# A change to a kernel

A Trainium2 kernel in Tile for eight cores. Each change is traced through the code before it is run; then its result is given, and at the end why.

## The inputs

From the reference program:

~~~python
D_MODEL = 1024
BATCH = 1
SEQ = 2048
DEPTH = 1
CHUNK = 64
MEM_LEN = 256
FOX_HEADS = 8
FOX_HEAD_DIM = 64
FOX_WIDTH = FOX_HEADS * FOX_HEAD_DIM
POOL_WIDTH = D_MODEL - FOX_WIDTH
POOL_WINDOWS = (2, 4, 8, 16)
POOL_GROUPS = len(POOL_WINDOWS)
POOL_GROUP_DIM = POOL_WIDTH // POOL_GROUPS
IN_COLS = 3 * FOX_WIDTH + POOL_WIDTH + FOX_HEADS
MEM_HEADS = 4
MEM_HEAD_DIM = 128
MEM_WIDTH = MEM_HEADS * MEM_HEAD_DIM
D_FF = ((-(-8 * D_MODEL // 3) + 255) // 256) * 256
Q_BLOCK = 128
EPS = 1e-6
kernel_name = "fox_pool_hybrid_encoder"
_drawn_inputs = setup_float32
def setup_float32(seed: int = 0) -> dict:
    key = jax.random.key(0)
    ks = jax.random.split(key, 24)
    f32 = jnp.float32
    D = D_MODEL
    def nrm(k, shape, fan_in):
        return jax.random.normal(k, shape, f32) * (fan_in ** -0.5)
    def gain(k, shape):
        return 1.0 + 0.05 * jax.random.normal(k, shape, f32)
    return {
        "x": jax.random.normal(ks[0], (BATCH, SEQ, D), f32),
        "mem": jax.random.normal(ks[1], (BATCH, MEM_LEN, D), f32),
        "g_mix": gain(ks[2], (DEPTH, D)),
        "w_in": nrm(ks[3], (DEPTH, D, IN_COLS), D),
        "b_forget": 3.0 + 0.5 * jax.random.normal(ks[4], (DEPTH, FOX_HEADS), f32),
        "g_q_fox": gain(ks[5], (DEPTH, FOX_HEAD_DIM)),
        "g_k_fox": gain(ks[6], (DEPTH, FOX_HEAD_DIM)),
        "w_pool": nrm(ks[7], (DEPTH, POOL_GROUPS, POOL_GROUP_DIM, POOL_GROUP_DIM), POOL_GROUP_DIM),
        "pool_scale": gain(ks[8], (DEPTH, POOL_WIDTH)),
        "w_out": nrm(ks[9], (DEPTH, D, D), D),
        "g_mem_q": gain(ks[10], (DEPTH, D)),
        "g_mem_kv": gain(ks[11], (DEPTH, D)),
        "w_mem_q": nrm(ks[12], (DEPTH, D, MEM_WIDTH), D),
        "w_mem_kv": nrm(ks[13], (DEPTH, D, 2 * MEM_WIDTH), D),
        "g_q_mem": gain(ks[14], (DEPTH, MEM_HEAD_DIM)),
        "g_k_mem": gain(ks[15], (DEPTH, MEM_HEAD_DIM)),
        "w_mem_out": nrm(ks[16], (DEPTH, MEM_WIDTH, D), MEM_WIDTH),
        "g_ffn": gain(ks[17], (DEPTH, D)),
        "w_gate_up": nrm(ks[18], (DEPTH, D, 2 * D_FF), D),
        "w_down": nrm(ks[19], (DEPTH, D_FF, D), D_FF),
    }
def setup_float32(seed=0):
    import zlib
    import numpy as np
    out = dict(_drawn_inputs(seed))
    spreads = {}
    factors = {'g_q_fox': 6.075,
     'g_k_fox': 5.966,
     'g_mem_q': 8.0,
     'g_mem_kv': 8.0,
     'g_q_mem': 8.0,
     'g_k_mem': 8.0,
     'g_ffn': 8.0}
    for name, (base, spread) in spreads.items():
        noise = np.random.default_rng([zlib.crc32(name.encode()), seed]).standard_normal(out[name].shape)
        drawn = base * np.exp(spread * noise) if base else spread * noise
        out[name] = __import__('jax').numpy.asarray(drawn.astype(out[name].dtype))
    for name, factor in factors.items():
        out[name] = (out[name] * factor).astype(out[name].dtype)
    return out
def setup_inputs():
    return {k: jnp.asarray(v).astype(jnp.bfloat16) for k, v in setup_float32(0).items()}
~~~

## The kernel

This version passes the check below.

~~~python
import numpy as np
import ml_dtypes
import concourse.bass as bass
import concourse.tile as tile
from concourse import mybir
from concourse.kernels.custom_comms.mesh import (
    tile_mesh_allgather_device,
    tile_mesh_alltoall_device,
)
BF = mybir.dt.bfloat16
HF = mybir.dt.float16
F32 = mybir.dt.float32
ALU = mybir.AluOpType
ACT = mybir.ActivationFunctionType
AX = mybir.AxisListType
GROUPS = [list(range(8))]
EPS = 1e-6
NEG = -1.0e30
FT = 22
def input_shard_spec():
    allc = ("core_a", "core_b", "hbm")
    return {"w_mem_kv": (None, None, allc), "b_forget": (None, allc)}
def _tables():
    bf = ml_dtypes.bfloat16
    i = np.arange(128)
    ident = np.eye(128)
    mask_n = np.where(i[None, :] <= i[:, None], 0.0, NEG)
    mask_t = mask_n.T
    cb = np.concatenate([ident, mask_n, mask_t], axis=1).astype(bf)
    tri = (i[:, None] <= i[None, :]).astype(np.float32)
    cf = np.concatenate([tri, np.ones((128, 128))], axis=1).astype(np.float32)
    band = np.zeros((8, 128, 3, 128))
    for c in range(8):
        w = (2, 4, 8, 16)[c // 2]
        t = i[None, :]
        s = i[:, None]
        inside = (s <= t) & (s > t - w)
        band[c, :, 0] = inside / w - (s == t)
        band[c, :, 1] = (s - 128 > t - w) / w
        band[c, :, 2] = inside / np.minimum(t + 1, w) - (s == t)
    return cb, cf, band.astype(np.float16), ident.astype(np.float16)
def kernel(tc, ins, outs):
    nc = tc.nc
    out = outs[0][0]
    x = ins["x"][0]
    cb_np, cf_np, band_np, id_np = _tables()
    cb_d = nc.inline_tensor(cb_np, name="cb")
    id_d = nc.inline_tensor(id_np, name="idh")
    cf_d = nc.inline_tensor(cf_np, name="cf")
    band_d = nc.inline_tensor(band_np, name="band")
    land = [nc.dram_tensor(f"land{i}", [8 * 128, 1024], BF) for i in range(2)]
    pid = nc.partition_id()
    GU0, T0, R0, W0 = 0, 65536, 90112, 135168
    MQ0, MO0, AA0 = 151552, 159744, 167936
    with (
        tc.tile_pool(name="big", bufs=1) as big,
        tc.tile_pool(name="cst", bufs=1) as cst,
        tc.tile_pool(name="main", bufs=1) as mp,
        tc.tile_pool(name="sm", bufs=3) as sm,
        tc.tile_pool(name="ps", bufs=2, space=bass.MemoryType.PSUM) as ps,
    ):
        nc.scalar.preload_act_table_set("natural_log_exp_and_others")
        def bank(name, tag="m"):
            return ps.tile([128, 512], F32, tag=tag, name=name)
        def tbank(name, dt=HF, tag="m"):
            return ps.tile([128, 1024], dt, tag=tag, name=name)
        winb = big.tile([128, 8, 258], BF, offset=T0 + 18048, name="winb")
        win = big.tile([128, 8, 258], HF, offset=R0 + 10240, name="win")
        w_in = ins["w_in"][0].rearrange("(k p) c -> p k c", p=128)
        cb = cst.tile([128, 3, 128], BF, name="cbt")
        nc.sync.dma_start(out=cb[:], in_=cb_d[:, :].rearrange("p (a b) -> p a b", a=3))
        gr = cst.tile([38, 128], BF, name="gr")
        row = 0
        for nm, n in (("g_mix", 8), ("g_mem_q", 8), ("g_mem_kv", 8), ("g_ffn", 8), ("pool_scale", 4), ("g_q_mem", 1), ("g_k_mem", 1)):
            eng = nc.sync if row == 0 else nc.gpsimd
            eng.dma_start(out=gr[row : row + n, :], in_=ins[nm][0].rearrange("(k p) -> k p", p=128))
            row += n
        for j in range(4):
            nc.scalar.dma_start(
                out=winb[:, :, j * 64 : (j + 1) * 64],
                in_=w_in[:, :, bass.ds(pid * 64 + j * 512, 64)],
            )
        with nc.allow_non_contiguous_dma("forget column"):
            nc.scalar.dma_start(
                out=winb[:, :, 256:257], in_=w_in[:, :, bass.ds(pid + 2048, 1)]
            )
        xT = [big.tile([128, 8, 256], BF, offset=GU0 + 32768 + 4096 * n, name=f"xT{n}") for n in range(8)]
        for n in range(8):
            nc.sync.dma_start_transpose(out=xT[n][:], in_=x[n * 256 : (n + 1) * 256, :])
        gk2 = cst.tile([128, 2, 64], BF, name="gk2")
        nc.gpsimd.dma_start(out=gk2[:, 0, :], in_=ins["g_q_fox"][:, :].to_broadcast([128, 64]))
        nc.gpsimd.dma_start(out=gk2[:, 1, :], in_=ins["g_k_fox"][:, :].to_broadcast([128, 64]))
        identh = cst.tile([128, 128], HF, name="identh")
        nc.gpsimd.dma_start(out=identh[:], in_=id_d[:, :])
        cf = big.tile([128, 256], F32, offset=R0 + 31136, name="cft")
        nc.gpsimd.dma_start(out=cf[:], in_=cf_d[:, :])
        bfg = cst.tile([128, 1], BF, name="bfg")
        with nc.allow_non_contiguous_dma("broadcast scalar"):
            nc.gpsimd.dma_start(out=bfg[:], in_=ins["b_forget"][:, :].to_broadcast([128, 1]))
        band = cst.tile([128, 3, 128], HF, name="bandt")
        nc.gpsimd.dma_start(out=band[:], in_=band_d[bass.ds(pid, 1)].rearrange("o p a b -> p (o a) b"))
        gB = [big.tile([128, 1024], BF, offset=R0 + 32768 + 2048 * n, name=f"gB{n}") for n in range(2)]
        for n, nm in enumerate(("g_mem_q", "g_ffn")):
            nc.gpsimd.dma_start(out=gB[n][:], in_=ins[nm][:, :].to_broadcast([128, 1024]))
        ident, mask_n, mask_t = cb[:, 0, :], cb[:, 1, :], cb[:, 2, :]
        tri, ones = cf[:, 0:128], cf[:, 128:256]
        neg_half = cst.tile([128, 16], F32, name="neg_half")
        nc.vector.memset(neg_half[:], -0.5)
        ones_b = cst.tile([128, 2], BF, name="ones_b")
        nc.vector.memset(ones_b[:], 1.0)
        gt = cst.tile([128, 40], F32, name="gt")
        gp = tbank("gp", BF)
        nc.tensor.transpose(gp[:, 0:8], gr[0:8, :], ident[0:8, 0:8])
        nc.vector.tensor_copy(gt[:, 0:8], gp[:, 0:8])
        for k in range(8):
            nc.vector.tensor_scalar(win[:, k, 0:257], winb[:, k, 0:257], gt[:, k : k + 1], None, op0=ALU.mult)
        gp2 = tbank("gp2", BF)
        nc.tensor.transpose(gp2[:, 0:38], gr[:], ident[0:38, 0:38])
        nc.vector.tensor_copy(gt[:, 8:38], gp2[:, 8:38])
        gfox = cst.tile([128, 64], F32, name="gfox")
        nc.vector.scalar_tensor_tensor(gfox[:], gk2[:, 0, :], 0.125, gk2[:, 1, :], op0=ALU.mult, op1=ALU.mult)
        gmem = cst.tile([128, 1], F32, name="gmem")
        nc.vector.scalar_tensor_tensor(gmem[:], gt[:, 36:37], 128.0 ** -0.5, gt[:, 37:38], op0=ALU.mult, op1=ALU.mult)
        bfg32 = cst.tile([128, 1], F32, name="bfg32")
        nc.vector.tensor_copy(bfg32[:], bfg[:])
        kts, qts, v1s, pzs, qns, kns = [], [], [], [], [], []
        for ch in range(4):
            kts.append(big.tile([128, 512], HF, offset=R0 + 18464 + 1024 * ch, name=f"kt{ch}"))
            qts.append(big.tile([128, 512], HF, offset=AA0 + 1024 * ch, name=f"qt{ch}"))
            v1s.append(big.tile([128, 4, 66], HF, offset=R0 + 22560 + 544 * ch, name=f"v1{ch}"))
            pzs.append(big.tile([128, 4, 128], HF, offset=R0 + 24736 + 1024 * ch, name=f"pz{ch}"))
            qns.append(big.tile([128, 4, 72], HF, offset=R0 + 28832 + 576 * ch, name=f"qn{ch}"))
            nc.gpsimd.memset(v1s[ch][:, :, 64:66], 1.0)
            nc.gpsimd.memset(pzs[ch][:, :, 0:64], 0.0)
            nc.gpsimd.memset(qns[ch][:, :, 64:67], 64.0)
        for n in range(2):
            kns.append(big.tile([128, 4, 72], HF, offset=T0 + 15616 + 576 * n, name=f"kn{n}"))
            nc.gpsimd.memset(kns[n][:, :, 67:69], 64.0)
        cats = [big.tile([128, 128], HF, offset=T0 + 17536 + 256 * n, name=f"cat{n}") for n in range(2)]
        for n in range(2):
            nc.gpsimd.memset(cats[n][:, 64:128], 0.0)
        lsum = cst.tile([128, 16], F32, name="lsum")
        nc.vector.memset(lsum[:], 0.0)
        lsg = cst.tile([128, 16], F32, name="lsg")
        zcur = {}
        def p1_tile(i):
            ch, j = i // 4, i % 4
            if j == 0:
                zcur[ch] = big.tile([128, 4, 264], F32, tag="zs", offset=T0 + 4096, bufs=2, name="zs")
            zs = zcur[ch]
            xi = xT[i // 2][:, :, (i % 2) * 128 : (i % 2 + 1) * 128]
            sq = big.tile([128, 8, 128], BF, offset=T0, bufs=2, tag="sq", name="sq")
            nc.scalar.activation(sq[:], xi, ACT.Square)
            zp = bank("zp")
            for k in range(8):
                nc.tensor.matmul(zp[:, 0:257], lhsT=xi[:, k, :], rhs=win[:, k, 0:257], start=(k == 0), stop=(k == 7))
            for k in range(8):
                nc.tensor.matmul(zp[:, 257:258], lhsT=sq[:, k, :], rhs=ones_b[:, 0:1], start=(k == 0), stop=(k == 7))
            nc.any.tensor_copy(zs[:, j, 0:258], zp[:, 0:258])
        def p1_fin(ch):
            t0 = ch * 4
            zs, kn, qn = zcur[ch], kns[ch % 2], qns[ch]
            qk2 = big.tile([128, 4, 128], F32, tag="qk2", offset=T0 + 12544, name="qk2")
            nc.scalar.activation(qk2[:], zs[:, :, 0:128], ACT.Square)
            st = sm.tile([128, 3, 4], F32, tag="st", name="st")
            ss = sm.tile([128, 4, 2], F32, tag="ssz", name="ssz")
            nc.vector.reduce_sum(ss[:], qk2[:].rearrange("p j (a d) -> p j a d", a=2), axis=AX.X)
            nc.vector.tensor_scalar(st[:, 2, :], zs[:, :, 257], 1.0 / 1024, EPS, op0=ALU.mult, op1=ALU.add)
            em = sm.tile([128, 4], F32, tag="em", name="em")
            nc.vector.tensor_scalar(em[:], st[:, 2, :], EPS, None, op0=ALU.mult)
            for a in range(2):
                nc.vector.scalar_tensor_tensor(st[:, a, :], ss[:, :, a], 1.0 / 64, em[:], op0=ALU.mult, op1=ALU.add)
            rr = sm.tile([128, 3, 4], F32, tag="rr", name="rr")
            nc.gpsimd.tensor_tensor(rr[:].rearrange("p a b -> p (a b)"), st[:].rearrange("p a b -> p (a b)"), neg_half[:, 0:12], op=ALU.pow)
            kf = big.tile([128, 4, 64], F32, tag="kf", offset=T0 + 14592, name="kf")
            nc.gpsimd.tensor_tensor(kf[:], zs[:, :, 64:128], gfox[:].unsqueeze(1).to_broadcast([128, 4, 64]), op=ALU.mult)
            def rb(a):
                return rr[:, a, :].unsqueeze(2).to_broadcast([128, 4, 64])
            fz = sm.tile([128, 4], F32, tag="fz", name="fz")
            nc.vector.tensor_mul(fz[:], zs[:, :, 256], rr[:, 2, :])
            nc.vector.tensor_scalar(fz[:], fz[:], bfg32[:], None, op0=ALU.add)
            nc.vector.tensor_mul(qn[:, :, 0:64], zs[:, :, 0:64], rb(0))
            nc.vector.tensor_mul(kn[:, :, 0:64], kf[:], rb(1))
            fa = sm.tile([128, 4], F32, tag="fa", name="fa")
            nc.vector.scalar_tensor_tensor(fa[:], fz[:], -1.0, fz[:], op0=ALU.mult, op1=ALU.min)
            nc.scalar.activation(fa[:], fa[:], ACT.Exp)
            nc.scalar.activation(fa[:], fa[:], ACT.Ln, bias=1.0)
            nc.vector.scalar_tensor_tensor(lsg[:, t0 : t0 + 4], fz[:], 0.0, fa[:], op0=ALU.min, op1=ALU.subtract)
            for j in range(4):
                i = t0 + j
                if i:
                    nc.vector.tensor_add(lsum[:, i : i + 1], lsum[:, i - 1 : i], lsg[:, i - 1 : i])
            cp = bank("cp")
            nc.tensor.matmul(cp[:, 0:4], lhsT=tri, rhs=lsg[:, t0 : t0 + 4], start=True, stop=False)
            nc.tensor.matmul(cp[:, 0:4], lhsT=ones, rhs=lsum[:, t0 : t0 + 4], start=False, stop=True)
            ncs = sm.tile([128, 4], F32, tag="ncs", name="ncs")
            nc.vector.tensor_scalar(ncs[:], cp[:, 0:4], -1.0 / 64, None, op0=ALU.mult)
            for m in range(3):
                nc.vector.tensor_copy(kn[:, :, 64 + m], ncs[:])
                if m < 2:
                    nc.vector.tensor_sub(ncs[:], ncs[:], kn[:, :, 64 + m])
            kp = tbank("kp")
            for j in range(4):
                nc.tensor.transpose(kp[0:67, 512 + j * 128 : 640 + j * 128], qn[:, j, 0:67], identh[:])
            for j in range(4):
                nc.tensor.transpose(kp[0:69, j * 128 : (j + 1) * 128], kn[:, j, 0:69], identh[:])
            nc.vector.tensor_copy(qts[ch][0:67, :], kp[0:67, 512:1024])
            nc.vector.tensor_copy(kts[ch][0:69, :], kp[0:69, 0:512])
            nc.gpsimd.tensor_tensor(v1s[ch][:, :, 0:64], zs[:, :, 128:192], rb(2), op=ALU.mult)
            nc.gpsimd.tensor_tensor(pzs[ch][:, :, 64:128], zs[:, :, 192:256], rb(2), op=ALU.mult)
        sends, recvs = [], []
        for s in range(2):
            sends.append(big.tile([128, 8, 128], HF, offset=R0 + 14368 + 2048 * s, name=f"send{s}"))
            recvs.append(mp.tile([128, 8, 128], HF, name=f"recv{s}"))
        mxs, q2s, pcs, ops = {}, {}, {}, {}
        def nch(i):
            return i // 4 + 1
        def width(i, c):
            return min(i + 1 - c * 4, 4)
        def pass1(i, c):
            if c == 0:
                mxs[i] = sm.tile([128, 4], F32, tag="mx", name="mx")
            n = width(i, c)
            s1 = bank("s1", "a")
            last = c == nch(i) - 1
            nc.tensor.matmul(s1[:, 0 : n * 128], lhsT=qts[i // 4][0:67, i % 4 * 128 : i % 4 * 128 + 128], rhs=kts[c][0:67, 0 : n * 128], start=True, stop=not last)
            if last:
                nc.tensor.matmul(s1[:, (n - 1) * 128 : n * 128], lhsT=ident, rhs=mask_n, start=False, stop=True)
            nc.vector.reduce_max(mxs[i][:, c : c + 1], s1[:, 0 : n * 128], axis=AX.X)
        def rowmax(i):
            mx = mxs.pop(i)
            qn, j = qns[i // 4], i % 4
            nm = mx[:, 0:1]
            if nch(i) > 1:
                nm = sm.tile([128, 1], F32, tag="nm", name="nm")[:]
                nc.vector.tensor_reduce(nm, mx[:, 0 : nch(i)], axis=AX.X, op=ALU.max)
            nc.vector.tensor_scalar(qn[:, j, 67:68], nm, -1.0 / 64, None, op0=ALU.mult)
            nc.vector.scalar_tensor_tensor(qn[:, j, 68:69], nm, -1.0 / 64, qn[:, j, 67:68], op0=ALU.mult, op1=ALU.subtract)
        def q2(i):
            q2p = tbank("q2p")
            nc.tensor.transpose(q2p[0:69, 0:128], qns[i // 4][:, i % 4, 0:69], identh[:])
            q2s[i] = big.tile([128, 128], HF, tag="q2", offset=T0 + 16768, bufs=3, name="q2")
            nc.vector.tensor_copy(q2s[i][0:69, :], q2p[0:69, 0:128])
        def pass2(i, c):
            n = width(i, c)
            s2 = bank("s2", "b")
            for j in range(n):
                sl = s2[:, j * 128 : (j + 1) * 128]
                diag = c * 4 + j == i
                nc.tensor.matmul(sl, lhsT=kts[c][0:69, j * 128 : (j + 1) * 128], rhs=q2s[i][0:69, :], start=True, stop=not diag)
                if diag:
                    nc.tensor.matmul(sl, lhsT=ident, rhs=mask_t, start=False, stop=True)
            pc = big.tile([128, 512], HF, offset=AA0 + 4096, bufs=3, tag="pc", name="pc")
            nc.scalar.activation(pc[:, 0 : n * 128], s2[:, 0 : n * 128], ACT.Exp)
            pcs[i, c] = pc
        def pv(i, c):
            if c == 0:
                ops[i] = bank("op", "o")
            pc = pcs.pop((i, c))
            for j in range(width(i, c)):
                nc.tensor.matmul(ops[i][:, 0:65], lhsT=pc[:, j * 128 : (j + 1) * 128], rhs=v1s[c][:, j, 0:65], start=(c + j == 0), stop=(c * 4 + j == i))
        def fin(i):
            op, cat = ops.pop(i), cats[i % 2]
            rl = sm.tile([128, 1], F32, tag="rl", name="rl")
            nc.vector.reciprocal(rl[:], op[:, 64:65])
            nc.vector.tensor_scalar(cat[:, 0:64], op[:, 0:64], rl[:], None, op0=ALU.mult)
            cp2 = op[:, 128:256]
            nc.tensor.matmul(cp2, lhsT=pzs[i // 4][:, i % 4, :], rhs=band[:, 2 if i == 0 else 0, :], start=True, stop=False)
            if i:
                nc.tensor.matmul(cp2, lhsT=pzs[(i - 1) // 4][:, (i - 1) % 4, :], rhs=band[:, 1, :], start=False, stop=False)
            nc.tensor.matmul(cp2, lhsT=cat[:], rhs=identh[:], start=False, stop=True)
            nc.any.tensor_copy(sends[i // 8][:, i % 8, :], cp2)
        def attention(i):
            nxt = nch(i + 1) if i < 15 else 0
            for c in range(max(nch(i), nxt)):
                if c < nch(i):
                    pass2(i, c)
                if c < nxt:
                    pass1(i + 1, c)
                if 0 < c <= nch(i):
                    pv(i, c - 1)
            if i < 15:
                rowmax(i + 1)
            if (i, nch(i) - 1) in pcs:
                pv(i, nch(i) - 1)
            if i < 15:
                q2(i + 1)
            fin(i)
        gu = [big.tile([128, 8, 2, 512 if f < 20 else 256], BF, offset=GU0 + f * 4096, name=f"gu{f}") for f in range(0, FT, 4)]
        wc = big.tile([128, 8, 1024], HF, offset=W0, name="wc")
        wop = big.tile([128, 4, 1024], BF, offset=MO0, name="wop")
        wef = big.tile([128, 4, 1024], HF, offset=MQ0, name="wef")
        wpl = big.tile([128, 4, 128], BF, offset=T0 + 22176, name="wpl")
        def load_mid():
            w_out = ins["w_out"][0]
            nc.sync.dma_start(out=wop[:], in_=w_out[512:1024, :].rearrange("(g p) c -> p g c", p=128))
            nc.sync.dma_start(out=wpl[:], in_=ins["w_pool"][0].rearrange("g p d -> p g d"))
            nc.gpsimd.dma_start(out=wc[0:64, :, :], in_=w_out[0:512, :].rearrange("(r p) c -> p r c", p=64))
        def fold_pool():
            tp = tbank("tp", BF)
            for g in range(4):
                nc.tensor.transpose(tp[:, g * 128 : (g + 1) * 128], wpl[:, g, :], ident)
            wps = big.tile([128, 4, 128], HF, offset=T0 + 23200, name="wps")
            for g in range(4):
                nc.vector.tensor_scalar(wps[:, g, :], tp[:, g * 128 : (g + 1) * 128], gt[:, 32 + g : 33 + g], None, op0=ALU.mult)
            for g in range(4):
                for hf in range(2):
                    ep = bank("ep")
                    nc.tensor.matmul(ep[:], lhsT=wps[:, g, :], rhs=wop[:, g, hf * 512 : (hf + 1) * 512], start=True, stop=True)
                    nc.scalar.copy(wef[0:64, g, hf * 512 : (hf + 1) * 512], ep[0:64, :])
                    nc.scalar.copy(wc[64:128, 2 * g + 1, hf * 512 : (hf + 1) * 512], ep[64:128, :])
            nc.sync.dma_start(out=wc[64:128, 0:8:2, :], in_=wef[0:64, :, :])
        kvs = sm.tile([128, 2, 128], HF, tag="kvs", bufs=1, name="kvs")
        kva = big.tile([128, 8, 256], HF, offset=R0 + 38400, name="kva")
        mkt = big.tile([128, 4, 256], HF, offset=R0 + 43008, name="mkt")
        def mem_load():
            wkvb = big.tile([128, 8, 128], BF, offset=R0 + 4096, name="wkvb")
            wkv = big.tile([128, 8, 128], HF, offset=AA0 + 7168, name="wkv")
            nc.sync.dma_start(out=wkvb[:], in_=ins["w_mem_kv"][0].rearrange("(k p) c -> p k c", p=128))
            mts = []
            for m in range(2):
                mt = big.tile([128, 1024], BF, offset=R0 + 2048 * m, name=f"mt{m}")
                nc.sync.dma_start(out=mt[:], in_=ins["mem"][0, m * 128 : (m + 1) * 128, :])
                mts.append(mt)
            return (wkv, wkvb), mts
        def rstd(ss, n, scale, tag):
            t = sm.tile([128, 4], F32, tag=tag + "t", bufs=2, name=tag + "t")
            nc.vector.tensor_scalar(t[:, 0:n], ss, scale, EPS, op0=ALU.mult, op1=ALU.add)
            r = sm.tile([128, 4], F32, tag=tag + "r", bufs=2, name=tag + "r")
            nc.gpsimd.tensor_tensor(r[:, 0:n], t[:, 0:n], neg_half[:, 0:n], op=ALU.pow)
            return r
        def mem_kv(wkv, mts):
            wkv, wkvb = wkv
            for k in range(8):
                nc.gpsimd.tensor_scalar(wkv[:, k, :], wkvb[:, k, :], gt[:, 16 + k : 17 + k], None, op0=ALU.mult)
            mT = big.tile([128, 2, 1024], BF, offset=R0 + 6144, name="mT")
            for m in range(2):
                junk = big.tile([128, 8, 128], BF, tag="sq", bufs=2, offset=T0, name="junk")
                ss = sm.tile([128, 1], F32, tag="ssm", bufs=2, name="ssm")
                nc.scalar.activation(junk[:].rearrange("p a b -> p (a b)"), mts[m][:], ACT.Square, accum_out=ss[:])
                r = rstd(ss[:], 1, 1.0 / 1024, "rm")
                mp_ = tbank("mp_", BF)
                for k in range(8):
                    nc.tensor.transpose(mp_[:, k * 128 : (k + 1) * 128], mts[m][:, k * 128 : (k + 1) * 128], ident)
                nc.vector.tensor_copy(mT[:, m, :], mp_[:])
                zb = bank("zb")
                for k in range(8):
                    nc.tensor.matmul(zb[:, 0:128], lhsT=mT[:, m, k * 128 : (k + 1) * 128], rhs=wkv[:, k, :], start=(k == 0), stop=(k == 7))
                nc.vector.tensor_scalar(kvs[:, m, :], zb[:, 0:128], r[:, 0:1], None, op0=ALU.mult)
            tile_mesh_allgather_device(tc, kva[:], kvs[:].rearrange("p a b -> p (a b)"), "R P F -> S P R F", replica_groups=GROUPS, stream="kv")
        def mem_keys():
            for m in range(2):
                src = kva[:, 0:4, m * 128 : (m + 1) * 128]
                sq = mp.tile([128, 4, 128], F32, tag="p2", bufs=2, name="sqk")
                nc.vector.tensor_mul(sq[:], src, src)
                ss = sm.tile([128, 4], F32, tag="ssk", bufs=2, name="ssk")
                nc.vector.reduce_sum(ss[:], sq[:], axis=AX.X)
                r = rstd(ss[:], 4, 1.0 / 128, "rk")
                mkn = mp.tile([128, 4, 128], HF, tag="m5", bufs=2, name="mkn")
                tp = tbank("tpk")
                for hh in range(4):
                    nc.vector.tensor_scalar(mkn[:, hh, :], src[:, hh, :], r[:, hh : hh + 1], None, op0=ALU.mult)
                    nc.tensor.transpose(tp[:, hh * 128 : (hh + 1) * 128], mkn[:, hh, :], identh[:])
                nc.vector.tensor_scalar(mkt[:, :, m * 128 : (m + 1) * 128], tp[:, 0:512].rearrange("p (h m) -> p h m", h=4), gmem[:], None, op0=ALU.mult)
        wq = big.tile([128, 8, 512], BF, offset=MQ0, name="wq")
        wmo = big.tile([128, 4, 1024], BF, offset=MO0, name="wmo")
        def load_late():
            nc.sync.dma_start(out=wq[:], in_=ins["w_mem_q"][0].rearrange("(k p) c -> p k c", p=128))
            nc.sync.dma_start(out=wmo[:], in_=ins["w_mem_out"][0].rearrange("(k p) c -> p k c", p=128))
        def load_gu():
            src = ins["w_gate_up"][0].rearrange("(k p) c -> p k c", p=128)
            for f in range(0, 22, 4):
                w = min(4, 22 - f) * 128
                for half in range(2):
                    c0 = half * 2816 + f * 128
                    nc.sync.dma_start(out=gu[f // 4][:, :, half, :], in_=src[:, :, c0 : c0 + w])
        wd = [None] * FT
        def load_wd():
            src = ins["w_down"][0].rearrange("(f p) c -> p f c", p=128)
            a = big.tile([128, 16, 1024], BF, offset=R0, name="wda")
            b = big.tile([128, 6, 1024], BF, offset=W0, name="wdb")
            for f in range(0, 16, 4):
                nc.sync.dma_start(out=a[:, f : f + 4, :], in_=src[:, f : f + 4, :])
            nc.sync.dma_start(out=b[:], in_=src[:, 16:22, :])
            for f in range(FT):
                wd[f] = a[:, f, :] if f < 16 else b[:, f - 16, :]
        def norm_T(h, g):
            hn = mp.tile([128, 1024], HF, tag="p2", bufs=2, name="hn")
            ss = sm.tile([128, 1], F32, tag="ssh", bufs=2, name="ssh")
            nc.scalar.activation(hn[:], h[:], ACT.Square, accum_out=ss[:])
            r = rstd(ss[:], 1, 1.0 / 1024, "rh")
            hn2 = mp.tile([128, 1024], HF, tag="hb", bufs=2, name="hn2")
            nc.vector.scalar_tensor_tensor(hn2[:], h[:], r[:, 0:1], g[:], op0=ALU.mult, op1=ALU.mult)
            tp = tbank("tph")
            for k in range(8):
                nc.tensor.transpose(tp[:, k * 128 : (k + 1) * 128], hn2[:, k * 128 : (k + 1) * 128], identh[:])
            hT = mp.tile([128, 8, 128], HF, tag="hT", bufs=2, name="hT")
            nc.vector.tensor_copy(hT[:].rearrange("p a b -> p (a b)"), tp[:])
            return hT
        def chain(s):
            xo = mp.tile([128, 1024], BF, tag="hb", bufs=2, name="xo")
            nc.sync.dma_start(out=xo[:], in_=x[bass.ds(pid * 128 + s * 1024, 128), :])
            h = mp.tile([128, 1024], F32, tag="h", bufs=2, name="h")
            for hf in range(2):
                wo = bank("wo")
                for r in range(8):
                    nc.tensor.matmul(wo[:], lhsT=recvs[s][:, r, :], rhs=wc[:, r, hf * 512 : (hf + 1) * 512], start=(r == 0), stop=(r == 7))
                nc.vector.tensor_add(h[:, hf * 512 : (hf + 1) * 512], wo[:], xo[:, hf * 512 : (hf + 1) * 512])
            hT = norm_T(h, gB[0])
            mq = bank("mq")
            for k in range(8):
                nc.tensor.matmul(mq[:], lhsT=hT[:, k, :], rhs=wq[:, k, :], start=(k == 0), stop=(k == 7))
            sq = mp.tile([128, 4, 128], F32, tag="p2", bufs=2, name="sqq")
            nc.scalar.activation(sq[:].rearrange("p a b -> p (a b)"), mq[:], ACT.Square)
            ss = sm.tile([128, 4], F32, tag="ssq", bufs=2, name="ssq")
            nc.vector.reduce_sum(ss[:], sq[:], axis=AX.X)
            r = rstd(ss[:], 4, 1.0 / 128, "rq")
            mqn = mp.tile([128, 4, 128], HF, tag="m5", bufs=2, name="mqn")
            tp = tbank("tpq")
            for hh in range(4):
                nc.vector.tensor_scalar(mqn[:, hh, :], mq[:, hh * 128 : (hh + 1) * 128], r[:, hh : hh + 1], None, op0=ALU.mult)
                nc.tensor.transpose(tp[:, hh * 128 : (hh + 1) * 128], mqn[:, hh, :], identh[:])
            mqT = mp.tile([128, 4, 128], HF, tag="m5", bufs=2, name="mqT")
            nc.vector.tensor_copy(mqT[:].rearrange("p a b -> p (a b)"), tp[:, 0:512])
            pm = mp.tile([128, 4, 256], HF, tag="p2", bufs=2, name="pm")
            sums = sm.tile([128, 4], F32, tag="sums", bufs=2, name="sums")
            for h2 in range(2):
                sc = bank("sc")
                for u in range(2):
                    nc.tensor.matmul(sc[:, u * 256 : (u + 1) * 256], lhsT=mqT[:, 2 * h2 + u, :], rhs=mkt[:, 2 * h2 + u, :], start=True, stop=True)
                nmx = sm.tile([128, 2], F32, tag="nmx", bufs=2, name="nmx")
                nc.vector.tensor_reduce(nmx[:], sc[:].rearrange("p (u m) -> p u m", u=2), axis=AX.X, op=ALU.max, negate=True)
                for u in range(2):
                    nc.scalar.activation(pm[:, 2 * h2 + u, :], sc[:, u * 256 : (u + 1) * 256], ACT.Exp, bias=nmx[:, u : u + 1], accum_out=sums[:, 2 * h2 + u : 2 * h2 + u + 1])
            rs = sm.tile([128, 4], F32, tag="rs", bufs=2, name="rs")
            nc.vector.reciprocal(rs[:], sums[:])
            tp = tbank("tpp")
            for hh in range(4):
                nc.vector.tensor_scalar(pm[:, hh, :], pm[:, hh, :], rs[:, hh : hh + 1], None, op0=ALU.mult)
                for m in range(2):
                    nc.tensor.transpose(tp[:, (hh * 2 + m) * 128 : (hh * 2 + m + 1) * 128], pm[:, hh, m * 128 : (m + 1) * 128], identh[:])
            pT = mp.tile([128, 8, 128], HF, tag="p2", bufs=2, name="pT")
            nc.vector.tensor_copy(pT[:].rearrange("p a b -> p (a b)"), tp[:])
            mo = bank("mo")
            for hh in range(4):
                for m in range(2):
                    nc.tensor.matmul(mo[:, hh * 128 : (hh + 1) * 128], lhsT=kva[:, 4 + hh, m * 128 : (m + 1) * 128], rhs=pT[:, hh * 2 + m, :], start=(m == 0), stop=(m == 1))
            moT = mp.tile([128, 4, 128], HF, tag="m5", bufs=2, name="moT")
            nc.scalar.copy(moT[:].rearrange("p a b -> p (a b)"), mo[:])
            for hf in range(2):
                wo = bank("wo2")
                for hh in range(4):
                    nc.tensor.matmul(wo[:], lhsT=moT[:, hh, :], rhs=wmo[:, hh, hf * 512 : (hf + 1) * 512], start=(hh == 0), stop=(hh == 3))
                nc.vector.tensor_add(h[:, hf * 512 : (hf + 1) * 512], wo[:], h[:, hf * 512 : (hf + 1) * 512])
            return h, norm_T(h, gB[1])
        def ffn_up(s, hT):
            if s == 0:
                aT = big.tile([128, FT, 128], HF, offset=AA0, name="actA")
            else:
                aT = big.tile([128, FT, 128], HF, offset=R0 + 32768, name="actB")
            for f0 in range(0, FT, 4):
                nf = min(4, FT - f0)
                g, u = bank("fg", "a"), bank("fu", "b")
                for j in range(nf):
                    for half, dst in enumerate((g, u)):
                        for k in range(8):
                            nc.tensor.matmul(dst[:, j * 128 : (j + 1) * 128], lhsT=gu[f0 // 4][:, k, half, j * 128 : (j + 1) * 128], rhs=hT[:, k, :], start=(k == 0), stop=(k == 7))
                w = nf * 128
                th = big.tile([128, 512], F32, tag="th", bufs=2, offset=AA0 + 5632, name="th")
                nc.scalar.activation(th[:, 0:w], g[:, 0:w], ACT.Tanh, scale=0.5)
                tg = big.tile([128, 512], HF, tag="tg", offset=AA0 + 9728, name="tg")
                nc.vector.scalar_tensor_tensor(tg[:, 0:w], th[:, 0:w], 1.0, g[:, 0:w], op0=ALU.add, op1=ALU.mult)
                nc.vector.scalar_tensor_tensor(aT[:, f0 : f0 + nf, :].rearrange("p a b -> p (a b)"), tg[:, 0:w], 0.5, u[:, 0:w], op0=ALU.mult, op1=ALU.mult)
            return aT
        def ffn_down(s, h, aT):
            ot = mp.tile([128, 1024], BF, tag="hb", bufs=2, name="ot")
            for hf in range(2):
                o = bank("fo", "o")
                for f in range(FT):
                    nc.tensor.matmul(o[:], lhsT=aT[:, f, :], rhs=wd[f][:, hf * 512 : (hf + 1) * 512], start=(f == 0), stop=(f == FT - 1))
                nc.vector.tensor_add(ot[:, hf * 512 : (hf + 1) * 512], o[:], h[:, hf * 512 : (hf + 1) * 512])
            tile_mesh_allgather_device(tc, land[s][:, :].rearrange("(r p) c -> p r c", r=8), ot[:], "R P F -> S P R F", replica_groups=GROUPS, stream=f"o{s}")
            nc.sync.dma_start(out=out[s * 1024 : (s + 1) * 1024, :], in_=land[s][:, :])
        for i in range(4):
            p1_tile(i)
        p1_fin(0)
        wkv, mts = mem_load()
        load_mid()
        for i in range(4, 8):
            p1_tile(i)
        p1_fin(1)
        pass1(0, 0)
        rowmax(0)
        q2(0)
        for i in range(8):
            attention(i)
            p1_tile(8 + i)
            if i % 4 == 3:
                p1_fin(2 + i // 4)
        tile_mesh_alltoall_device(tc, recvs[0][:], sends[0][:], replica_groups=GROUPS, stream="a0")
        for i in range(8, 16):
            attention(i)
        tile_mesh_alltoall_device(tc, recvs[1][:], sends[1][:], replica_groups=GROUPS, stream="a1")
        mem_kv(wkv, mts)
        fold_pool()
        load_late()
        load_gu()
        mem_keys()
        hA, hTA = chain(0)
        hB, hTB = chain(1)
        load_wd()
        aA = ffn_up(0, hTA)
        ffn_down(0, hA, aA)
        aB = ffn_up(1, hTB)
        ffn_down(1, hB, aB)
~~~

## The check

Each version is built for the chip and then run in the instruction-level simulator with its race detector on. The run must end, and the outputs must be finite and agree with the reference within bounds. A version can fail by a data race, a semaphore race, a deadlock, NaN or inf, wrong values, a read of memory that it has not written, or a refusal by the build. The simulator fills memory that was never written with NaN and refuses most reads of bytes that still belong to an earlier tile. Tile gives a tile its slot at its first write; tiles of one tag take their slots in the order in which the code first writes them, while other ready work may be reordered; a deadlock over slots is found when the kernel is built. The race detector takes semaphore waits and drains, with what follows from them, as order. Queue order serves between TensorE's matmuls and transposes, except in the row-tile case below; on another engine it does not order a compute instruction's write after an earlier compute instruction's read, whatever the distance. It also counts as data races, when nothing orders them, two engines on one PSUM bank and 32-partition quadrant, reads included; two matmuls from different row tiles of one tiling mode into one bank and quadrant; and two Pool instructions in which different Q7 cores both read or both write the same 16 partitions, the cores being counted from each operand's start partition. A wait on an engine's compute instruction covers its earlier compute instructions. Most reads of SBUF or PSUM bytes last written under another tensor's name are refused, padding included.

## Change 1, to the kernel above

~~~diff
--- before.py
+++ after.py
@@ -121,6 +121,7 @@
         nc.vector.scalar_tensor_tensor(gfox[:], gk2[:, 0, :], 0.125, gk2[:, 1, :], op0=ALU.mult, op1=ALU.mult)
         gmem = cst.tile([128, 1], F32, name="gmem")
         nc.vector.scalar_tensor_tensor(gmem[:], gt[:, 36:37], 128.0 ** -0.5, gt[:, 37:38], op0=ALU.mult, op1=ALU.mult)
+        mark = cst.tile([128, 1], F32, name="mark")
         bfg32 = cst.tile([128, 1], F32, name="bfg32")
         nc.vector.tensor_copy(bfg32[:], bfg[:])
         kts, qts, v1s, pzs, qns, kns = [], [], [], [], [], []
@@ -171,9 +172,10 @@
             for a in range(2):
                 nc.vector.scalar_tensor_tensor(st[:, a, :], ss[:, :, a], 1.0 / 64, em[:], op0=ALU.mult, op1=ALU.add)
             rr = sm.tile([128, 3, 4], F32, tag="rr", name="rr")
-            nc.gpsimd.tensor_tensor(rr[:].rearrange("p a b -> p (a b)"), st[:].rearrange("p a b -> p (a b)"), neg_half[:, 0:12], op=ALU.pow)
+            nc.scalar.activation(st[:], st[:], ACT.Ln)
+            nc.scalar.activation(rr[:], st[:], ACT.Exp, scale=-0.5)
             kf = big.tile([128, 4, 64], F32, tag="kf", offset=T0 + 14592, name="kf")
-            nc.gpsimd.tensor_tensor(kf[:], zs[:, :, 64:128], gfox[:].unsqueeze(1).to_broadcast([128, 4, 64]), op=ALU.mult)
+            nc.vector.tensor_tensor(kf[:], zs[:, :, 64:128], gfox[:].unsqueeze(1).to_broadcast([128, 4, 64]), op=ALU.mult)
             def rb(a):
                 return rr[:, a, :].unsqueeze(2).to_broadcast([128, 4, 64])
             fz = sm.tile([128, 4], F32, tag="fz", name="fz")
@@ -206,8 +208,8 @@
                 nc.tensor.transpose(kp[0:69, j * 128 : (j + 1) * 128], kn[:, j, 0:69], identh[:])
             nc.vector.tensor_copy(qts[ch][0:67, :], kp[0:67, 512:1024])
             nc.vector.tensor_copy(kts[ch][0:69, :], kp[0:69, 0:512])
-            nc.gpsimd.tensor_tensor(v1s[ch][:, :, 0:64], zs[:, :, 128:192], rb(2), op=ALU.mult)
-            nc.gpsimd.tensor_tensor(pzs[ch][:, :, 64:128], zs[:, :, 192:256], rb(2), op=ALU.mult)
+            nc.vector.tensor_tensor(v1s[ch][:, :, 0:64], zs[:, :, 128:192], rb(2), op=ALU.mult)
+            nc.vector.tensor_tensor(pzs[ch][:, :, 64:128], zs[:, :, 192:256], rb(2), op=ALU.mult)
         sends, recvs = [], []
         for s in range(2):
             sends.append(big.tile([128, 8, 128], HF, offset=R0 + 14368 + 2048 * s, name=f"send{s}"))
@@ -286,7 +288,7 @@
             if i < 15:
                 q2(i + 1)
             fin(i)
-        gu = [big.tile([128, 8, 2, 512 if f < 20 else 256], BF, offset=GU0 + f * 4096, name=f"gu{f}") for f in range(0, FT, 4)]
+        gu = {}
         wc = big.tile([128, 8, 1024], HF, offset=W0, name="wc")
         wop = big.tile([128, 4, 1024], BF, offset=MO0, name="wop")
         wef = big.tile([128, 4, 1024], HF, offset=MQ0, name="wef")
@@ -295,7 +297,9 @@
             w_out = ins["w_out"][0]
             nc.sync.dma_start(out=wop[:], in_=w_out[512:1024, :].rearrange("(g p) c -> p g c", p=128))
             nc.sync.dma_start(out=wpl[:], in_=ins["w_pool"][0].rearrange("g p d -> p g d"))
-            nc.gpsimd.dma_start(out=wc[0:64, :, :], in_=w_out[0:512, :].rearrange("(r p) c -> p r c", p=64))
+            late = nc.gpsimd.tensor_copy(mark[:], xT[7][:, 7, 0:1])
+            with tc.issue_after(late.ins):
+                nc.gpsimd.dma_start(out=wc[0:64, :, :], in_=w_out[0:512, :].rearrange("(r p) c -> p r c", p=64))
         def fold_pool():
             tp = tbank("tp", BF)
             for g in range(4):
@@ -323,16 +327,20 @@
                 nc.sync.dma_start(out=mt[:], in_=ins["mem"][0, m * 128 : (m + 1) * 128, :])
                 mts.append(mt)
             return (wkv, wkvb), mts
-        def rstd(ss, n, scale, tag):
+        def rstd(ss, n, scale, tag, pool=False):
             t = sm.tile([128, 4], F32, tag=tag + "t", bufs=2, name=tag + "t")
             nc.vector.tensor_scalar(t[:, 0:n], ss, scale, EPS, op0=ALU.mult, op1=ALU.add)
             r = sm.tile([128, 4], F32, tag=tag + "r", bufs=2, name=tag + "r")
-            nc.gpsimd.tensor_tensor(r[:, 0:n], t[:, 0:n], neg_half[:, 0:n], op=ALU.pow)
+            if pool:
+                nc.gpsimd.tensor_tensor(r[:, 0:n], t[:, 0:n], neg_half[:, 0:n], op=ALU.pow)
+            else:
+                nc.scalar.activation(t[:, 0:n], t[:, 0:n], ACT.Ln)
+                nc.scalar.activation(r[:, 0:n], t[:, 0:n], ACT.Exp, scale=-0.5)
             return r
         def mem_kv(wkv, mts):
             wkv, wkvb = wkv
             for k in range(8):
-                nc.gpsimd.tensor_scalar(wkv[:, k, :], wkvb[:, k, :], gt[:, 16 + k : 17 + k], None, op0=ALU.mult)
+                nc.any.tensor_scalar(wkv[:, k, :], wkvb[:, k, :], gt[:, 16 + k : 17 + k], None, op0=ALU.mult)
             mT = big.tile([128, 2, 1024], BF, offset=R0 + 6144, name="mT")
             for m in range(2):
                 junk = big.tile([128, 8, 128], BF, tag="sq", bufs=2, offset=T0, name="junk")
@@ -367,10 +375,11 @@
         def load_late():
             nc.sync.dma_start(out=wq[:], in_=ins["w_mem_q"][0].rearrange("(k p) c -> p k c", p=128))
             nc.sync.dma_start(out=wmo[:], in_=ins["w_mem_out"][0].rearrange("(k p) c -> p k c", p=128))
-        def load_gu():
+        def load_gu(lo, hi):
             src = ins["w_gate_up"][0].rearrange("(k p) c -> p k c", p=128)
-            for f in range(0, 22, 4):
+            for f in range(lo, hi, 4):
                 w = min(4, 22 - f) * 128
+                gu[f // 4] = big.tile([128, 8, 2, w], BF, offset=GU0 + f * 4096, name=f"gu{f}")
                 for half in range(2):
                     c0 = half * 2816 + f * 128
                     nc.sync.dma_start(out=gu[f // 4][:, :, half, :], in_=src[:, :, c0 : c0 + w])
@@ -384,11 +393,11 @@
             nc.sync.dma_start(out=b[:], in_=src[:, 16:22, :])
             for f in range(FT):
                 wd[f] = a[:, f, :] if f < 16 else b[:, f - 16, :]
-        def norm_T(h, g):
+        def norm_T(h, g, pool):
             hn = mp.tile([128, 1024], HF, tag="p2", bufs=2, name="hn")
             ss = sm.tile([128, 1], F32, tag="ssh", bufs=2, name="ssh")
             nc.scalar.activation(hn[:], h[:], ACT.Square, accum_out=ss[:])
-            r = rstd(ss[:], 1, 1.0 / 1024, "rh")
+            r = rstd(ss[:], 1, 1.0 / 1024, "rh", pool)
             hn2 = mp.tile([128, 1024], HF, tag="hb", bufs=2, name="hn2")
             nc.vector.scalar_tensor_tensor(hn2[:], h[:], r[:, 0:1], g[:], op0=ALU.mult, op1=ALU.mult)
             tp = tbank("tph")
@@ -397,16 +406,21 @@
             hT = mp.tile([128, 8, 128], HF, tag="hT", bufs=2, name="hT")
             nc.vector.tensor_copy(hT[:].rearrange("p a b -> p (a b)"), tp[:])
             return hT
-        def chain(s):
-            xo = mp.tile([128, 1024], BF, tag="hb", bufs=2, name="xo")
+        states = {}
+        def load_res(s):
+            xo = big.tile([128, 1024], BF, offset=R0 + 2048 * s, name=f"xo{s}")
             nc.sync.dma_start(out=xo[:], in_=x[bass.ds(pid * 128 + s * 1024, 128), :])
+            return xo
+        def chain(s, xo):
             h = mp.tile([128, 1024], F32, tag="h", bufs=2, name="h")
             for hf in range(2):
                 wo = bank("wo")
                 for r in range(8):
                     nc.tensor.matmul(wo[:], lhsT=recvs[s][:, r, :], rhs=wc[:, r, hf * 512 : (hf + 1) * 512], start=(r == 0), stop=(r == 7))
                 nc.vector.tensor_add(h[:, hf * 512 : (hf + 1) * 512], wo[:], xo[:, hf * 512 : (hf + 1) * 512])
-            hT = norm_T(h, gB[0])
+            yield
+            hT = norm_T(h, gB[0], s == 1)
+            yield
             mq = bank("mq")
             for k in range(8):
                 nc.tensor.matmul(mq[:], lhsT=hT[:, k, :], rhs=wq[:, k, :], start=(k == 0), stop=(k == 7))
@@ -414,7 +428,7 @@
             nc.scalar.activation(sq[:].rearrange("p a b -> p (a b)"), mq[:], ACT.Square)
             ss = sm.tile([128, 4], F32, tag="ssq", bufs=2, name="ssq")
             nc.vector.reduce_sum(ss[:], sq[:], axis=AX.X)
-            r = rstd(ss[:], 4, 1.0 / 128, "rq")
+            r = rstd(ss[:], 4, 1.0 / 128, "rq", s == 1)
             mqn = mp.tile([128, 4, 128], HF, tag="m5", bufs=2, name="mqn")
             tp = tbank("tpq")
             for hh in range(4):
@@ -422,6 +436,7 @@
                 nc.tensor.transpose(tp[:, hh * 128 : (hh + 1) * 128], mqn[:, hh, :], identh[:])
             mqT = mp.tile([128, 4, 128], HF, tag="m5", bufs=2, name="mqT")
             nc.vector.tensor_copy(mqT[:].rearrange("p a b -> p (a b)"), tp[:, 0:512])
+            yield
             pm = mp.tile([128, 4, 256], HF, tag="p2", bufs=2, name="pm")
             sums = sm.tile([128, 4], F32, tag="sums", bufs=2, name="sums")
             for h2 in range(2):
@@ -441,6 +456,7 @@
                     nc.tensor.transpose(tp[:, (hh * 2 + m) * 128 : (hh * 2 + m + 1) * 128], pm[:, hh, m * 128 : (m + 1) * 128], identh[:])
             pT = mp.tile([128, 8, 128], HF, tag="p2", bufs=2, name="pT")
             nc.vector.tensor_copy(pT[:].rearrange("p a b -> p (a b)"), tp[:])
+            yield
             mo = bank("mo")
             for hh in range(4):
                 for m in range(2):
@@ -452,7 +468,8 @@
                 for hh in range(4):
                     nc.tensor.matmul(wo[:], lhsT=moT[:, hh, :], rhs=wmo[:, hh, hf * 512 : (hf + 1) * 512], start=(hh == 0), stop=(hh == 3))
                 nc.vector.tensor_add(h[:, hf * 512 : (hf + 1) * 512], wo[:], h[:, hf * 512 : (hf + 1) * 512])
-            return h, norm_T(h, gB[1])
+            yield
+            states[s] = h, norm_T(h, gB[1], s == 1)
         def ffn_up(s, hT):
             if s == 0:
                 aT = big.tile([128, FT, 128], HF, offset=AA0, name="actA")
@@ -497,19 +514,29 @@
             p1_tile(8 + i)
             if i % 4 == 3:
                 p1_fin(2 + i // 4)
+            if i == 4:
+                mem_kv(wkv, mts)
+            if i == 6:
+                fold_pool()
+                load_late()
         tile_mesh_alltoall_device(tc, recvs[0][:], sends[0][:], replica_groups=GROUPS, stream="a0")
+        mem_keys()
+        xos = [load_res(0), load_res(1)]
+        chA = chain(0, xos[0])
         for i in range(8, 16):
             attention(i)
+            if i == 8:
+                load_gu(0, 16)
+            else:
+                next(chA, None)
+        for _ in chA:
+            pass
         tile_mesh_alltoall_device(tc, recvs[1][:], sends[1][:], replica_groups=GROUPS, stream="a1")
-        mem_kv(wkv, mts)
-        fold_pool()
-        load_late()
-        load_gu()
-        mem_keys()
-        hA, hTA = chain(0)
-        hB, hTB = chain(1)
+        for _ in chain(1, xos[1]):
+            pass
+        load_gu(16, 22)
         load_wd()
-        aA = ffn_up(0, hTA)
-        ffn_down(0, hA, aA)
-        aB = ffn_up(1, hTB)
-        ffn_down(1, hB, aB)
+        aA = ffn_up(0, states[0][1])
+        ffn_down(0, states[0][0], aA)
+        aB = ffn_up(1, states[1][1])
+        ffn_down(1, states[1][0], aB)
~~~

### Trace

**Step 1. The hunks.**
- New tile `mark` in `cst`, [128,1] F32.
- `p1_fin`: Pool `pow` becomes ScalarE `Ln` on `st` in place, then `Exp` with `scale=-0.5` into `rr`. `kf`, `v1s` and `pzs` products move from Pool to VectorE.
- `gu` becomes a dict, filled in `load_gu(lo, hi)`.
- `load_mid`: a Pool copy of `xT[7]` into `mark`, then the `wc[0:64]` DMA under `issue_after`.
- `rstd` and `norm_T` take a `pool` flag; the `wkv` scaling moves to `nc.any`.
- `xo` leaves tag "hb" for `big` at R0 + 2048·s; `chain` becomes a generator with five yields and a result in `states`.
- Driver: `mem_kv` after i=4, `fold_pool` and `load_late` after i=6, `mem_keys` and both `xo` loads after a0, `chain(0)` between attentions 9..15, `load_gu(0,16)` after attention 8, `load_gu(16,22)` after chain 1.

**Step 2. Rsqrt by Ln and Exp.** Is every element of `st` written before the whole-tile `Ln`? `st[:, 2, :]` is written by one `tensor_scalar`, and `st[:, 0, :]` and `st[:, 1, :]` by the loop over `a`, so all 12 columns are. Each is a mean square plus a positive term, so the logarithm is finite, and exp(-0.5·ln v) equals v to the power -0.5. `rr` is [128,3,4], as `st` is. In `rstd` the three steps all use `0:n`. The preloaded set holds both exp and ln, and the Trainium skill's ScalarE page gives `natural_log_exp_and_others` for that pair; its table error, up to 165 ULP for exp, is tiny beside fp16 operands.

**Step 3. The VectorE products.** `kf` takes two SBUF inputs, `zs` and the broadcast `gfox`, both from partition 0, so no quadrant mismatch arises. `v1s[ch][:, :, 0:64]` and `pzs[ch][:, :, 64:128]` take `rb(2)`, the same form that `nc.vector.tensor_mul(qn...)` uses with `rb(0)`. The remaining columns still come from the Pool memsets, written under the same names. `nc.any.tensor_scalar` for `wkv` may land on VectorE or ScalarE; its scalar `gt[:, 16 + k : 17 + k]` is a per-partition F32 column, which either takes. `gt[:, 8:38]` is written in the setup.

**Step 4. `mark` and `issue_after`.** The copy reads `xT[7][:, 7, 0:1]`, bf16, written by the transposing DMA, and writes F32 in SBUF: legal on Pool. `xT[7]` gains one reader, traced before anything overlays it. The edge runs from the `wc` DMA back to an earlier Pool instruction, so no cycle forms. `mark` has no reader, which costs nothing.

**Step 5. `gu` over `xT`.** `gu8` at 32768 and `gu12` at 49152 each take 8·2·512·2 = 16384 bytes, so they cover 32768..65536, all eight `xT`. The last readers are `p1_tile(15)`, traced at i=7, and the `mark` copy. `load_gu(0, 16)` comes at i=8, so every release needed is of work already traced. `gu0` and `gu4` at 0..32768 overlay nothing. `gu16` is 65536..81920 and `gu20`, width 256, is 81920..90112: over `sq`, `zs`, `qk2`, `kf`, `kn`, `q2`, `cat`, `winb`, `wpl`, `wps`. Those end with attention 15 and `fold_pool`, and `load_gu(16, 22)` stands after both. Keys 0..5 match `gu[f0 // 4]`.

**Step 6. Early `mem_kv`.** Does it overwrite live data during attention? `wkv` is AA0+7168..9216, and `pc` is AA0+4096 with 3·1024 bytes, ending at AA0+7168: they touch without overlap. `mT` is R0+6144..10240, and `win` begins at R0+10240. `kva` is R0+38400..42496, above `gB`, which ends at 36864. `junk` shares tag "sq" with `p1_tile`; it has the same shape, and each user releases it after one pass (junk has no reader at all). The slots circulate.

**Step 7. Early `fold_pool` and `load_late`.** `wef` is at MQ0 and `wop` at MO0; `wq` and `wmo` come over them. `wq` waits for the DMA `in_=wef[0:64, :, :]`, which precedes it in the code. `wpl` starts at T0+22176, exactly where `winb` ends. `wps` ends at T0+24224, inside the 24576 before R0. `wc` partitions 0..63 come from Pool's DMA, 64..127 odd from ScalarE, 64..127 even from the `wef` DMA; `chain(0)` reads them later under the one tile.

**Step 8. `xo`.** `xo0` is R0..2048 and `xo1` R0+2048..4096, exactly over `mt0` and `mt1`. Those are last read in `mem_kv` at i=4; `load_res` runs after i=7. `wda` over R0..R0+32768 waits for `xo1`'s reader in chain 1, which is traced before `load_wd`.

**Step 9. The generator by hand.** i=9 runs to the first yield (`wo`), i=10 `norm_T`, i=11 `mqT`, i=12 `pT`, i=13 the `wo2` additions, i=14 ends it and sets `states[0]`. At i=15 `next(chA, None)` returns None, and the following `for` has no trips. `chain(1)` runs through and sets `states[1]`.

**Step 10. Slots with interleaving.** Can attention wait on a bank held across a yield? Tag "m" holds `wo`, `tph`, `mq` with `tpq`, `sc`, `tpp`, `mo`, `wo2`. Each is consumed before the next yield: `mq` and `tpq` before the third, `tpp` by the copy to `pT` before the fourth. `q2p` therefore finds slots released by earlier work. Tags "a", "b" and "o" are used by attention alone until the FFN. In `mp`, "p2" holds `pm` and then `pT`: two slots. "hT" is written A1, A2, B1, B2; A2 stays until `ffn_up(0)`, while B1 and B2 follow through the slot A1 freed, B1 being done after `mq`. Since slots come from a free pool, B2 needs no future release. "h" has two, one per chain.

**Step 11. Collectives.** The order becomes kv, a0, a1, o0, o1, identical on all cores, with distinct stream names. The helper's semaphore lines are left out. Could cores wait in a ring? `mem_keys` needs the peers' kv data, sent after only local work, and `chain(0)` needs a0, sent after `sends[0]` is full at i=7. No send waits on a later receive. `kva` and `recvs` have no earlier tenant.

**Step 12. Space.** `big` ends at AA0+10752 = 178688. `mp`: 4096 + 4096 + 2048 + 4096 + 4096 + 8192 = 26624; "hb" keeps its size through `hn2`. `cst`, padded to 32 bytes each, is about 3072 including `mark`; `sm` is about 1152 + 512 + 960 = 2624. The total is 211008, against about 208 KiB. The change adds only 32 of these.

**Step 13. Forecast.** No fault was found. The riskiest new accesses are the `gu8` and `gu12` loads over `xT` while attention runs, closed by `p1_tile(8 + i)` ending at i=7, and chain 0 sharing PSUM tag "m" with `q2p`, closed by each bank's being consumed before its `yield`. What remains open is the collective helper's unseen signalling in its new place. The version is expected to pass.

Verdict before the run: it passes the check (chance of passing: 81 in 100).

### Result

The version passed the check.

## Why change 1 passed

A near version deadlocked:

~~~text
concourse.bass_interp.DeadlockException: Deadlock detected!
Tile wdb_2085 (needed by I-2090, InstDMACopy from kernel.py::392) is waiting for a slot of tag 'offset=135168 bytes=12288 bufs=1 align_bytes=32' of pool 'big' (bufs=1); live tiles on the bytes of that tag's free slots: wc_244.
Tile gu20_243 (needed by I-1334, InstDMACopy from kernel.py::384) is waiting for a slot of tag 'offset=81920 bytes=8192 bufs=1 align_bytes=32' of pool 'big' (bufs=1); live tiles on the bytes of that tag's free slots: cat0_227, cat1_228.
[cut]
~~~

From that version to this one:

~~~diff
--- before.py
+++ after.py
@@ -289,5 +289,5 @@
                 q2(i + 1)
             fin(i)
-        gu = [big.tile([128, 8, 2, 512 if f < 20 else 256], BF, offset=GU0 + f * 4096, name=f"gu{f}") for f in range(0, FT, 4)]
+        gu = {}
         wc = big.tile([128, 8, 1024], HF, offset=W0, name="wc")
         wop = big.tile([128, 4, 1024], BF, offset=MO0, name="wop")
@@ -376,8 +376,9 @@
             nc.sync.dma_start(out=wq[:], in_=ins["w_mem_q"][0].rearrange("(k p) c -> p k c", p=128))
             nc.sync.dma_start(out=wmo[:], in_=ins["w_mem_out"][0].rearrange("(k p) c -> p k c", p=128))
-        def load_gu():
+        def load_gu(lo, hi):
             src = ins["w_gate_up"][0].rearrange("(k p) c -> p k c", p=128)
-            for f in range(0, 22, 4):
+            for f in range(lo, hi, 4):
                 w = min(4, 22 - f) * 128
+                gu[f // 4] = big.tile([128, 8, 2, w], BF, offset=GU0 + f * 4096, name=f"gu{f}")
                 for half in range(2):
                     c0 = half * 2816 + f * 128
@@ -526,5 +527,5 @@
             attention(i)
             if i == 8:
-                load_gu()
+                load_gu(0, 16)
             else:
                 next(chA, None)
@@ -534,4 +535,5 @@
         for _ in chain(1, xos[1]):
             pass
+        load_gu(16, 22)
         load_wd()
         aA = ffn_up(0, states[0][1])
~~~

The place most likely to break was the prefetch of `gu` into bytes that attention still uses. `gu16` and `gu20` start at T0 = 65536 and 81920; `gu20` covers 81920..90112, and `cats` sit at T0 + 17536 = 83072 and 83328. `fin(i)` writes and reads `cats[i % 2]` up to i = 15.

The near version called `load_gu()` whole inside the loop at `i == 8`. Its message shows `gu20` waiting for the bytes of `cat0` and `cat1`, which attentions 9 to 15 still need. The rule, from the message: a tile at a fixed offset waits until live tiles on its bytes are released. The message also shows `wdb` stuck on `wc`, which chain 1 still reads; `wdb` feeds only `ffn_down`, so that wait follows from the stall and does not start it. What held the attentions back, and so closes the cycle, is not in the printed part. One candidate, not shown, is tag "q2": its slots at T0 + 16768 to T0 + 17536 lie in the bytes of `gu20` too, and attentions 9 to 14 write them after `gu20` in code order.

Here `load_gu(0, 16)` at i = 8 reaches only 65536, over the dead `xT`, and `load_gu(16, 22)` stands after `chain(1, xos[1])`, when all users of `cats` have been traced. Moving `big.tile` into `load_gu` came with the split; since a tile takes its slot at its first write and not at the `tile()` call, the split should be the edit that matters, though no run separates the two.

On a chip. No chip run of this version is shown, and a pass in the simulator leaves that open.

The trace in hindsight. The forecast was right. Step 5 decided it: it bounded `gu8` and `gu12` at 65536, listed `cat` among the tenants under `gu16` and `gu20`, and closed on `load_gu(16, 22)` standing after them.

Step 13 ranked the `gu8`/`gu12` loads as riskiest, whereas the near version broke at `gu20`; Step 5 had covered that place.

One incomplete step. Step 10 has the "hT" slots and the tags "a", "b" and "o" right, and its list of tag "m" is complete for the banks of `chain`; the other users of that tag, apart from the `q2p` it names, are `gp`, `gp2`, `zp`, `cp`, `kp`, `mp_`, `zb`, `tp`, `ep` and `tpk`, all traced before `chain(0)` first runs. Its line on "p2" is too short: `sqk`, `hn` and `sqq` use that tag besides `pm` and `pT`, and the tags "m5" and "hb" were not checked.

Step 11 rested on left-out helper lines; the pass settles that doubt for the simulator.

To carry over. When weight loads into fixed offsets are moved ahead of running work, compare each tile's byte range with every tile the remaining work still uses, and place the loads whose range overlaps after the last such use in code order.
